# Two-layer gated transformer with global attention, banded attention and spatial mixing branches

A Trainium2 kernel in raw Bass, and a series of changes to it. Each change is traced through the code, then its result is given.

The kernel loops over two layers with `nc.Fori`, and in each layer every compute engine walks the same Python list `ORDER`, so the list fixes each engine's program order. Weights are split into high and low float32r parts in a ring of four slots: ACT writes `w_hi` and counts it in `hi_made`, Pool waits at `("split", n)` for n + 1 of `hi_made` before it makes the low part (in lines left out), and PE reads slots under `w_ready`. `bank_plan` assigns most PSUM stages to one or two of eight banks (`pt`, `pv` and `ot` use fixed banks 4 to 7); PE raises `filled`, the reading engine raises `drained`, and `begin` makes PE wait for the former holder's drain. DVE normalises and stages tiles, Pool computes inverse roots, and PE transposes the staged tiles for attention. Inside a layer, ordering across engines comes from explicit semaphores.

## The inputs

The reference program's inputs, by name, type and shape:

~~~text
x_prompt: float32 [1, 128, 1024]
x_sample: float32 [1, 512, 1024]
cache_a_k: float32 [1, 2, 128, 2, 64]
cache_a_v: float32 [1, 2, 128, 2, 64]
cache_b_k: float32 [1, 2, 128, 2, 64]
cache_b_v: float32 [1, 2, 128, 2, 64]
c: float32 [1, 1024]
c_ctx: float32 [1024]
w_mod: float32 [2, 1024, 3072]
b_mod: float32 [2, 3072]
w_in: float32 [2, 1024, 4096]
q_norm: float32 [2, 64]
k_norm: float32 [2, 64]
sink: float32 [2, 8]
sgu_g: float32 [2, 512]
sgu_b: float32 [2, 512]
w_spatial: float32 [2, 4, 128, 128]
b_spatial: float32 [2, 4, 128]
w_proj_a: float32 [2, 512, 1024]
w_proj_b: float32 [2, 512, 1024]
w_proj_c: float32 [2, 512, 1024]
w_gate: float32 [2, 1024, 3072]
b_gate: float32 [2, 3072]
w_out: float32 [2, 1024, 1024]
ln_g: float32 [2, 1024]
ln_b: float32 [2, 1024]
~~~

## The kernel

This version passes the check below. Parts that the changes do not touch are left out, as marked.

~~~python
from contextlib import ExitStack
import numpy as np
import concourse.bass as bass
from concourse import mybir
P = 128
F32 = mybir.dt.float32
F32R = mybir.dt.float32r
ALU = mybir.AluOpType
ACT = mybir.ActivationFunctionType
AX = mybir.AxisListType
D = 1024
DEPTH = 2
T = 5
TOK = T * P
HALF = TOK // 2
HD = 64
NKV = 2
GRP = 4
KT_D = D // P
BW = 512
KT_B = BW // P
COLS = 256
UK = 4
RAW = 3
RING = 4
EPS = 1e-6
ALPHA = (2 * DEPTH) ** 0.25
NEG = -1e30
CACHE = T
UNIT = 1024
BANKS = 8
IN_GROUPS = {"q_a": (0, 512), "kv_a": (512, 256), "g_a": (768, 512),
             "q_b": (1280, 512), "kv_b": (1792, 256), "g_b": (2048, 512),
             "u_c": (2560, 512), "v_c": (3072, 512), "g_c": (3584, 512)}
QUERY_TILES = (1, 2, 3, 4, 0)
HEADS = NKV * GRP
def key_slots(branch, tile):
    if tile == 0:
        return [(0, None)]
    if branch == "a":
        return [(s, None) for s in (1, 2, 3, 4, CACHE)]
    band = [(s, {-1: "before", 0: None, 1: "after"}[s - tile]) for s in (tile - 1, tile, tile + 1) if 1 <= s < T]
    return band + [(CACHE, None)]
def layer_order():
    order, units, split_units, uses, last_use = [], [], [], {}, {}
    waiting, turned = [], []
    def use(kind, index, rows, col, width):
        mine = []
        nk = UNIT // width
        for k0 in range(0, rows, nk):
            units.append((kind, index, k0, nk, col, width))
            mine.append(len(split_units))
            split_units.append(len(units) - 1)
        return mine
    def evacuate(n):
        ready = turned[:]
        del turned[:]
        for _ in range(min(n, len(waiting))):
            name, t = waiting.pop(0)
            order.append(("in", name, t))
            turned.append((name, t))
        for name, t in ready:
            br = name[-1]
            if name.startswith("kv"):
                order.append(("kt", br, t))
                if t == T - 1:
                    order.append(("kt", br, CACHE))
            if name.startswith("q"):
                order.extend([("qt", br, kv, t) for kv in range(NKV)])
    def dense(name, heavy):
        col, width = IN_GROUPS[name]
        mine = use("in", 0, KT_D, col, width)
        uses[name] = mine
        for n, u in enumerate(mine):
            order.append(("mm", name, n))
            last_use[u] = ("mm", name, n)
            if n == len(mine) - 1:
                evacuate(T)
                waiting.extend((name, t) for t in range(T))
            evacuate(1 if n < len(mine) - 1 else 2 if heavy else T)
    def flush():
        while waiting or turned:
            evacuate(T)
    def attention(br):
        n = HEADS * T
        order.extend([("s", br, 0), ("s", br, 1)])
        for i in range(n + 3):
            if i < n:
                order.append(("pt", br, i))
            if i + 2 < n:
                order.append(("s", br, i + 2))
            if 1 <= i <= n:
                order.append(("pv", br, i - 1))
            if i >= GRP + 1 and (i - 2) % GRP == GRP - 1:
                order.append(("ot", br, (i - 2) // GRP))
# ... lines 96 to 131 left out
    flush()
    for g in range(KT_B):
        order.append(("mix", g))
        if g:
            order.append(("ct", g - 1))
    order.append(("ct", KT_B - 1))
    gates(2)
    order.extend([("m", j) for j in range(KT_D - 2, KT_D)] + [("bc", 11)])
    uses["out0"] = use("out", 0, KT_D, 0, 512)
    uses["out1"] = use("out", 0, KT_D, 512, 512)
    for n, u in enumerate(uses["out0"]):
        order.append(("mm", "out0", n))
        last_use[u] = ("mm", "out0", n)
    order.extend([("out", 0, t) for t in range(T)] + [("out", 1, t) for t in range(T)])
    after = {}
    for n in range(RING, len(split_units)):
        after.setdefault(last_use[n - RING], []).append(n)
    for n, e in enumerate([("cols",), ("cols",), ("h", 3), ("h", 5), ("h", 7)][:RING]):
        after.setdefault(e, []).append(n)
    full = []
    for e in order:
        full.append(e)
        full.extend(("split", n) for n in after.get(e, []))
    return full, units, split_units, uses, last_use
ORDER, UNITS, SPLIT_UNITS, USES, LAST_USE = layer_order()
def bank_plan():
    place, former, count, holder = {}, {}, [0] * BANKS, [None] * BANKS
    taken, busy, clock = [-1] * BANKS, {}, 0
    def take(stage, banks, first=None, hold=False):
        nonlocal clock
        clock += 1
        if first is None:
            options = [b for b in range(0, BANKS, banks) if not any(b + i in busy.values() for i in range(banks))]
            first = min(options, key=lambda b: max(taken[b:b + banks]))
        if hold:
            busy[stage] = first
        place[stage] = (first, count[first])
        count[first] += 1
        former[stage] = sorted({holder[b] for b in range(first, first + banks)} - {None}, key=str)
        for b in range(first, first + banks):
            holder[b] = stage
            taken[b] = clock
    for e in ORDER:
        kind = e[0]
        busy.pop(e, None)
        if kind in ("mod", "bc", "kt", "qt"):
            take(e, 1)
        elif kind in ("cols", "h", "z", "y", "mix", "ct"):
            take(e, 2)
        elif kind == "mm" and e[2] == 0:
            for t in range(T):
                take(("out", 0, t) if e[1] == "out0" else ("in", e[1], t), 1, hold=True)
        elif kind == "out" and e[1] == 1:
            take(e, 1)
        elif kind == "s":
            take(e, 2, 2 * (e[2] % 2))
        elif kind == "ot":
            holder[6 + e[2] % 2] = e
    return place, former
PLACE, FORMER = bank_plan()
def build(nc, a, outs):
    with ExitStack() as ctx:
        def sb(name, shape, dt=F32):
            return ctx.enter_context(nc.sbuf_tensor(name, shape, dt))
        def sem(name):
            return ctx.enter_context(nc.semaphore(name))
        x = sb("x", [P, T, D])
        h_hi, h_lo = sb("h_hi", [P, KT_D, TOK], F32R), sb("h_lo", [P, KT_D, TOK], F32R)
        o_hi, o_lo = sb("o_hi", [P, KT_B, TOK], F32R), sb("o_lo", [P, KT_B, TOK], F32R)
# ... lines 201 to 223 left out
        nmr = sb("nmr", [P, T])
        with_eps = sb("with_eps", [P, 8])
        minus_half = sb("minus_half", [P, 8])
        ssq = sb("ssq", [P, 2, HEADS])
        rqk = sb("rqk", [P, 2, HEADS])
        top = sb("top", [P, 2 * GRP])
        neg_top = sb("neg_top", [P, 2 * GRP])
        psums = sb("psums", [P, 2 * GRP])
        psink = sb("psink", [P, 2 * GRP])
        rinv = sb("rinv", [P, 2, GRP])
        at0 = (nc.sbuf_base + 63) // 64 * 64
        MERGE = 20480
        ARENA = 59904
        sb("phase_memory", [P, (MERGE + ARENA + 64) // 4])
        def at(name, offset, shape, dt=F32):
            size = int(np.prod(shape[1:])) * 4
            assert offset + size <= MERGE + ARENA, name
            return nc.alloc_sbuf_tensor_at(name, shape, dt, offset=at0 + offset)
        merge = at("merge", 0, [P, KT_D, TOK])
        xn = at("xn", 0, [P, T, D])
        A0 = MERGE
        mod_rows = at("mod_rows", A0, [P, 2 * D])
        hf = at("hf", A0 + 10240, [P, 2, TOK])
        wsp_in = at("wsp_in", A0 + 16384, [P, KT_B, P])
        q_t = at("q_t", A0, [P, HEADS, TOK], F32R)
        k_hi = at("k_hi", A0 + 20480, [P, NKV, TOK + P], F32R)
        k_lo = at("k_lo", A0 + 26624, [P, NKV, TOK + P], F32R)
        vals = at("vals", A0 + 32768, [P, T, P])
        gate_br = at("gate_br", A0 + 35328, [P, T, BW])
        square = at("square", A0 + 45568, [P, 2, BW])
        rot_c = at("rot_c", A0 + 49664, [P, BW])
        rot_s = at("rot_s", A0 + 51712, [P, BW])
        q_st = at("q_st", A0 + 53760, [P, 3, BW])
        prob = at("prob", A0 + 45568, [P, 2, 5 * P])
        prob_t = at("prob_t", A0 + 50688, [P, 2, 5, P])
        og = at("og", A0 + 55808, [P, 2, COLS])
        vn = at("vn", A0, [P, T, BW])
        ug = at("ug", A0 + 10240, [P, T, BW])
        sgu_g = at("sgu_g", A0 + 20480, [P, BW])
        sgu_b = at("sgu_b", A0 + 22528, [P, BW])
        sg = at("sg", A0 + 45568, [P, 2, TOK])
        gy = at("gy", A0 + 50688, [P, 2, TOK])
        mod_raw = at("mod_raw", A0, [P, 2, UK, COLS])
        gate_bc = at("gate_bc", A0 + 8192, [P, 2, D])
        ln_g_bc = at("ln_g_bc", A0 + 16384, [P, D])
# ... lines 269 to 272 left out
        ps = ctx.enter_context(nc.psum_tensor("ps", [P, BANKS, 512], F32))
        def slot(b, banks=2):
            return ps[:, b:b + banks, :].rearrange("p b n -> p (b n)")
        loaded = sem("loaded")
# ... lines 277 to 299 left out
        og_ready, ot_full, ot_done = sem("og_ready"), sem("ot_full"), sem("ot_done")
        vn_in, vn_ready = sem("vn_in"), sem("vn_ready")
        mixed = sem("mixed")
        rows_ready = sem("rows_ready")
        gy_ready, merged = sem("gy_ready"), sem("merged")
        m_hi, m_ready = sem("m_hi"), sem("m_ready")
        y_done, nmr_ready, x_normed, x_scaled, x_done = (sem(n) for n in ("y_done", "nmr_ready", "x_normed", "x_scaled", "x_done"))
        state_out = sem("state_out")
        pe_step, act_step, dve_step, pool_step = (sem(n) for n in ("pe_step", "act_step", "dve_step", "pool_step"))
        final = sem("final")
        per_layer = [w_used, params, late, ends, *raw_full, mod_half, modg_in, hi_made, w_ready, *filled, *drained, var_ready,
                     rstd_ready, xn_ready, hh_ready, h_ready, wsp_ready, sq_ready, staged, t_hi, nm_ready,
                     sink_exp, p_turned, pt_a, pt_b, o_full, o_used, og_ready, ot_full, ot_done, vn_in, vn_ready,
                     mixed, rows_ready, gy_ready, merged, m_hi, m_ready, y_done, nmr_ready, x_normed, x_scaled,
                     x_done, state_out, pe_step, act_step, dve_step, pool_step]
        class Tally:
            def __init__(self, eng, step):
                self.eng, self.step, self.n = eng, step, {}
            def did(self, instruction, semaphore=None):
                s = semaphore or self.step
                instruction.then_inc(s, 1)
                self.n[s.name] = self.n.get(s.name, 0) + 1
                return s, self.n[s.name]
            def count(self, semaphore):
                return self.n.get(semaphore.name, 0)
        def wait_filled(eng, stage):
            s, k = PLACE[stage]
            eng.wait_ge(filled[s], k + 1)
            return s
        def wait_drained(eng, stage):
            s, k = PLACE[stage]
            eng.wait_ge(drained[s], k + 1)
        def raw_at(n):
            return n % RAW, 16 * (n // RAW + 1)
        with nc.Block() as block:
            @block.sync
            def _(sp):
                sp.dma_start(x[:, 0, :], a["x_prompt"][0]).then_inc(loaded, 16)
                for t in range(1, T):
                    sp.dma_start(x[:, t, :], a["x_sample"][0, (t - 1) * P:t * P, :]).then_inc(loaded, 16)
            @block.scalar
            def _(act):
                act.dma_start(c_in[:, 0, :], a["c_ctx"].rearrange("(j p) -> p j", p=P), allow_slow_non_contiguous=True).then_inc(setup, 16)
                act.dma_start(c_in[:, 1, :], a["c"][0].rearrange("(j p) -> p j", p=P), allow_slow_non_contiguous=True).then_inc(setup, 16)
                act.dma_start(rope[:, :, :, :], a["rope"]).then_inc(loaded, 16)
                act.wait_ge(setup, 32)
                act.wait_ge(consts, 1)
                act.activation(silu_c[:, :, 0:2], c_in[:, :, :].rearrange("p s j -> p j s"), ACT.Silu).then_inc(act_step, 1)
                act.wait_ge(act_step, 1)
            @block.gpsimd
            def _(pool):
                mine = [0]
                def step(ins):
                    mine[0] += 1
                    ins.then_inc(consts, 1)
                    pool.wait_ge(consts, mine[0])
                step(pool.memset(silu_c[:, :, :], 0.0))
                step(pool.memset(minus_half[:, :], -0.5))
# ... lines 358 to 371 left out
            def _(dve):
                dve.wait_ge(consts, 16)
                dve.tensor_copy(ident_r[:, :], ident[:, :]).then_inc(dve_step, 1)
                dve.tensor_copy(mask_r[:, :, :].rearrange("p s n -> p (s n)"), hf[:, 0, 0:2 * P]).then_inc(dve_step, 1)
                dve.wait_ge(dve_step, 2)
        with nc.Fori(0, DEPTH) as layer:
# ... lines 378 to 382 left out
            N_UNITS_MAIN = len(UNITS)
            def of_layer(name):
                src = a[name]
                return src[(bass.ds(layer, 1),) + (slice(None),) * (len(src.shape) - 1)]
            def unit_source(kind, index, k0, nk, col, width):
                w = w_of[(kind, index) if kind == "proj" else kind]
                rows = w[bass.ds(layer, 1), k0 * P:(k0 + nk) * P, col:col + width]
                return rows.rearrange("a (k p) n -> p (a k) n", p=P)
            with nc.Block() as block:
                def normalise(act, tally, t):
                    act.wait_ge(nmr_ready, t + 1)
                    tally.did(act.activation(x[:, t, :], x[:, t, :], ACT.Identity, bias=nmr[:, t:t + 1],
                                             scale=rstd[:, t:t + 1]), x_normed)
                def apply_ln_g(dve, did, t):
                    dve.wait_ge(x_normed, t + 1)
                    did(dve.tensor_tensor(x[:, t, :], x[:, t, :], ln_g_bc[:, :], ALU.mult), x_scaled)
                def add_ln_b(pool, did, t):
                    pool.wait_ge(x_scaled, t + 1)
                    did(pool.tensor_tensor(x[:, t, :], x[:, t, :], ln_b_bc[:, :], ALU.add), x_done)
                    if t == T - 1:
                        pool.wait_ge(x_done, T)
# ... lines 404 to 419 left out
                def _(pe):
                    tally = Tally(pe, pe_step)
                    def begin(stage):
                        for f in FORMER[stage]:
                            if f[0] == "ot":
                                pe.wait_ge(ot_done, TILE_NO[f[1:]] + 1)
                            else:
                                wait_drained(pe, f)
                        return PLACE[stage][0]
                    def split_product(out, st_hi, st_lo, mv_hi, mv_lo, start, stop):
                        pe.matmul(out, st_hi, mv_hi, start=start, stop=False)
                        pe.matmul(out, st_hi, mv_lo, start=False, stop=False)
                        return pe.matmul(out, st_lo, mv_hi, start=False, stop=stop)
                    def ring(u, k):
                        width = UNITS[SPLIT_UNITS[u]][5]
                        cols = slice(k * width, (k + 1) * width)
                        return w_hi[:, u % RING, cols], w_lo[:, u % RING, cols]
                    def tile_product(stage, u, k_first, ready):
                        _, _, _, nk, _, width = UNITS[SPLIT_UNITS[u]]
                        t, b = stage[2], PLACE[stage][0]
                        for k in range(nk):
                            kk = k_first + k
                            if ready is not None:
                                pe.wait_ge(ready, kk + 1)
                            wh, wl = ring(u, k)
                            tok = slice(t * P, (t + 1) * P)
                            last = split_product(ps[:, b, 0:width], h_hi[:, kk, tok], h_lo[:, kk, tok], wh, wl,
                                                 kk == 0, kk == KT_D - 1)
                        return last
# ... lines 449 to 464 left out
                    def channel_rows(stage, act_hi, act_lo, kt):
# ... lines 466 to 469 left out
                        for k in range(kt):
                            if j % 2 == 0 and k % UK == 0:
                                pe.wait_ge(w_ready, mine[k // UK] + 1)
                            wh, wl = ring(mine[k // UK], k % UK)
                            for part, (w, acts) in enumerate(((wh, act_hi), (wh, act_lo), (wl, act_hi))):
# ... lines 475 to 479 left out
                    for e in ORDER:
# ... lines 481 to 541 left out
                                else:
                                    src = k_st[:, k_buffer(t), kv, :, :]
                                last = pe.transpose(ps[:, s, kv * P:(kv + 1) * P],
                                                    src.rearrange("p d n -> p (d n)"), ident[:, :])
                            tally.did(last, filled[s])
                        elif kind == "qt":
                            _, br, kv, t = e
                            s = begin(e)
                            pe.wait_ge(staged, STAGED[("q", br, t)])
                            for hh in range(GRP):
                                head = kv * GRP + hh
                                last = pe.transpose(ps[0:HD, s, hh * P:(hh + 1) * P],
                                                    q_st[:, t % 3, head * HD:(head + 1) * HD], ident[:, :])
                            tally.did(last, filled[s])
                        elif kind == "s":
                            _, br, i = e
                            if i == 0:
                                for f in FORMER_OF_ATTENTION[br]:
                                    wait_drained(pe, f)
                            s = begin(e)
                            t, kv = QUERY_TILES[i // HEADS], i % HEADS // GRP
                            keys = key_slots(br, t)
                            q = q_t[:, i % HEADS, t * P:(t + 1) * P]
                            for col, width, src in key_runs(keys):
                                masks = [(n, m) for n, (_, m) in enumerate(keys) if m and col <= n * P < col + width]
# ... lines 567 to 575 left out
                        elif kind == "pt":
# ... lines 577 to 580 left out
                            if na:
                                pe.wait_ge(pt_a, na)
                            if nb:
                                pe.wait_ge(pt_b, nb)
                            first = pt_split(len(keys))
                            for n in range(len(keys)):
# ... lines 587 to 590 left out
                        elif kind == "pv":
# ... lines 592 to 594 left out
                            na, nb = PT_COUNT[(br, i)]
                            pe.wait_ge(pt_a, na + 1)
                            if len(keys) > pt_split(len(keys)):
                                pe.wait_ge(pt_b, nb + 1)
                            o = TILE_NO[(br, i // GRP)]
                            if hh == 0 and o >= 2:
                                pe.wait_ge(ot_done, o - 1)
                            for n, (ks, _) in enumerate(keys):
                                v = cache_v[:, "ab".index(br), kv * HD:(kv + 1) * HD] if ks == CACHE \
# ... lines 604 to 607 left out
                        elif kind == "ot":
                            o = TILE_NO[e[1:]]
                            pe.wait_ge(og_ready, o + 1)
                            for c in range(2):
                                last = pe.transpose(ps[:, 6 + o % 2, c * P:(c + 1) * P],
# ... lines 613 to 616 left out
                        elif kind == "y":
                            if e[2] == 0:
                                if e[1] < 2:
                                    pe.wait_ge(ot_done, TILE_NO[("ab"[e[1]], NKV * T - 1)] + 1)
                                else:
                                    for g in range(KT_B):
                                        wait_drained(pe, ("ct", g))
                            channel_rows(e, o_hi, o_lo, KT_B)
                        elif kind == "mix":
                            g = e[1]
                            s = begin(e)
                            pe.wait_ge(vn_ready, T)
                            pe.matmul(slot(s)[:, 0:4 * P], w_sp_t[:, g, :], vn[:, 0:4, g * P:(g + 1) * P],
                                      start=True, stop=True)
# ... lines 631 to 649 left out
                def _(act):
                    tally = Tally(act, act_step)
                    def load(sm, dst, src, by_element=False):
                        act.dma_start(dst, src, allow_slow_non_contiguous=by_element).then_inc(sm, 16)
                    load(params, b_mod_col[:, :], of_layer("b_mod")[:, 0:2 * D].rearrange("a (j p) -> p (a j)", p=P), True)
                    load(wsp_ready, wsp_in[:, :, :], of_layer("w_spatial").rearrange("a g p q -> p (a g) q"))
# ... lines 656 to 662 left out
                        keys = a[f"cache_{br}_k"][0, bass.ds(layer, 1)].rearrange("a p h d -> p (a h) d")
                        vs = a[f"cache_{br}_v"][0, bass.ds(layer, 1)].rearrange("a p h d -> p (a h d)")
                        for dup in range(2):
                            load(params, cache_k[:, n, :, dup, :], keys)
                        load(params, cache_v[:, n, :], vs)
                    load(params, b_gate_col[:, :], of_layer("b_gate").rearrange("a (j p) -> p (a j)", p=P), True)
                    load(params, b_sp_col[:, :], of_layer("b_spatial").rearrange("a g p -> p (a g)"), True)
                    def split_hi(n):
                        m = SPLIT_UNITS[n]
                        r, full = raw_at(m)
                        act.wait_ge(raw_full[r], full)
                        if n >= RING:
                            last = LAST_USE[n - RING]
                            if last in W_USED_NO:
                                act.wait_ge(w_used, W_USED_NO[last])
                            elif last[0] == "mm":
                                wait_filled(act, ("out", 0, T - 1) if last[1] == "out0" else ("in", last[1], T - 1))
                            else:
                                wait_filled(act, last)
                        tally.did(act.activation(w_hi[:, n % RING, :], raw[:, r, :], ACT.Copy), hi_made)
                    pt_b_done = 0
                    for e in ORDER:
                        kind = e[0]
                        if kind == "split":
                            split_hi(e[1])
                        elif kind == "mod" and e[1] >= 8:
                            g = e[1] - 8
                            if g < 3:
                                wait_filled(act, e)
                                for half in range(2):
                                    load(modg_in, mod_raw[:, half, :, :],
# ... lines 694 to 735 left out
                        elif kind == "s":
# ... lines 737 to 741 left out
                            if i >= 2:
                                act.wait_ge(p_turned, u - 1)
                            c = u % 8
                            tally.did(act.activation(prob[:, i % 2, 0:n], slot(s)[:, 0:n], ACT.Exp,
# ... lines 746 to 750 left out
                        elif kind == "pt":
# ... lines 752 to 754 left out
                            if nk > first:
                                u = UNIT_NO[(br, i)]
                                act.wait_ge(p_turned, u + 1)
                                if i >= 2:
                                    act.wait_ge(o_full, u - 1)
                                tally.did(act.activation(prob_t[:, i % 2, first:nk, :].rearrange("p k n -> p (k n)"),
                                                         ps[:, 5, 0:(nk - first) * P], ACT.Copy), pt_b)
                        elif kind == "ot":
                            _, br, j = e
                            o = TILE_NO[(br, j)]
                            t, kv = QUERY_TILES[j // NKV], j % NKV
                            act.wait_ge(ot_full, o + 1)
                            tally.did(act.activation(o_hi[:, 2 * kv:2 * kv + 2, t * P:(t + 1) * P],
                                                     ps[:, 6 + o % 2, 0:2 * P].rearrange("p (c n) -> p c n", c=2), ACT.Copy),
                                      t_hi)
                        elif kind == "z":
# ... lines 771 to 773 left out
                            if n >= 2:
                                wait_drained(act, ("y", (n - 2) // KT_D, (n - 2) % KT_D))
                            tally.did(act.activation(sg[:, j % 2, :].rearrange("p (b n) -> p b n", b=2),
                                                     ps[:, s:s + 2, 0:HALF], ACT.Sigmoid,
                                                     bias=b_gate_col[:, n:n + 1]), drained[s])
                            if r == 2 and j == 0:
                                for half in range(2):
                                    load(modg_in, mod_raw[:, half, :, :], unit_source("mod", 0, half * UK, UK, 8 * COLS, COLS))
                                load(ends, b_modg_bc[:, :], of_layer("b_mod")[:, 2 * D:3 * D].to_broadcast([P, D]))
                                load(ends, ln_g_bc[:, :], of_layer("ln_g").to_broadcast([P, D]))
                                load(ends, ln_b_bc[:, :], of_layer("ln_b").to_broadcast([P, D]))
                        elif kind == "ct":
                            g = e[1]
                            s = wait_filled(act, e)
                            tally.did(act.activation(o_hi[:, g, :], slot(s)[:, 0:TOK], ACT.Copy), t_hi)
                        elif kind == "m":
                            j = e[1]
                            act.wait_ge(merged, 2 * KT_D + j + 1 - KT_D)
                            if j == 0:
                                wait_filled(act, ("z", 2, KT_D - 1))
                            tally.did(act.activation(h_hi[:, j, :], merge[:, j, :], ACT.Copy), m_hi)
                        elif kind == "out" and e[1] == 1:
                            if e[2] >= 1:
                                normalise(act, tally, e[2] - 1)
                    normalise(act, tally, T - 1)
                    act.wait_ge(state_out, 64)
                @block.vector
                def _(dve):
                    tally = Tally(dve, dve_step)
                    did = tally.did
                    rstds = [0]
                    outs_seen = [0]
                    def after(token):
                        dve.wait_ge(*token)
                    def ask_rstd(instruction):
                        return did(instruction, var_ready)
                    def await_rstd():
                        rstds[0] += 1
                        dve.wait_ge(rstd_ready, rstds[0])
                    def moments(t, halves):
                        for n, src in enumerate(halves):
                            tok = did(dve.bn_stats(bn[:, t, n, :], src))
                        after(tok)
                        return dve.bn_aggr(mv[:, t, :], bn[:, t, 0:len(halves), :])
                    def drain(instruction, stage):
                        did(instruction, drained[PLACE[stage][0]])
                        wait_drained(dve, stage)
                    def rotate(dst, src, tab, heads, dup, stage):
                        half = HD // 2
                        rc = rot_c[:, 0:heads * HD].rearrange("p (h d) -> p h d", h=heads)
# ... lines 824 to 837 left out
                    def queries_or_keys(e, br, is_key):
                        _, _, t = e
                        s = wait_filled(dve, e)
                        heads = NKV if is_key else HEADS
                        src = ps[:, s, 0:heads * HD].rearrange("p (h d) -> p h d", h=heads)
                        if br == "a":
                            dve.wait_ge(sq_ready, SQ_NO[e] + 1)
                        if is_key and br == "b" and t == 0:
                            dve.wait_ge(state_out, 32)
                            for j in (KT_D - 2, KT_D - 1):
                                wait_drained(dve, ("y", 0, j))
                        if is_key:
                            did(dve.tensor_copy(vals[:, t, :], ps[:, s, P:2 * P]))
                            dst = k_st[:, k_buffer(t), :, :, :]
                        else:
                            dst = q_st[:, t % 3, :].rearrange("p (h d) -> p h d", h=heads)
                        if is_key and t >= 3:
                            wait_filled(dve, ("kt", br, t - 2))
                        if not is_key and t >= 3:
                            wait_filled(dve, ("qt", br, NKV - 1, t - 3))
                        stage = e
                        if tally.count(staged):
                            dve.wait_ge(staged, tally.count(staged))
                        if br == "a":
                            c = SQ_NO[e] % 2
                            ask_rstd(dve.tensor_reduce(ssq[:, c, 0:heads],
                                                       square[:, c, 0:heads * HD].rearrange("p (h d) -> p h d", h=heads),
                                                       axis=AX.X, op=ALU.add))
                            await_rstd()
                            flat = square[:, c, 0:heads * HD].rearrange("p (h d) -> p h d", h=heads)
                            drain(dve.tensor_tensor(flat, src, rqk[:, c, 0:heads].unsqueeze(2).to_broadcast([P, heads, HD]),
                                                    ALU.mult), e)
# ... lines 870 to 903 left out
                    for e in ORDER:
# ... lines 905 to 992 left out
                        elif kind == "pt":
                            _, br, i = e
                            first = pt_split(len(key_slots(br, QUERY_TILES[i // HEADS])))
                            u = UNIT_NO[(br, i)]
                            dve.wait_ge(p_turned, u + 1)
                            if i >= 2:
                                dve.wait_ge(o_full, u - 1)
                            did(dve.tensor_copy(prob_t[:, i % 2, 0:first, :].rearrange("p k n -> p (k n)"),
                                                ps[:, 4, 0:first * P]), pt_a)
                        elif kind == "pv" and e[2] % GRP == GRP - 1:
# ... lines 1003 to 1010 left out
                            if br == "b":
                                dve.wait_ge(sink_exp, u + 1 - SINK_FIRST)
                                after(did(dve.tensor_tensor(den, den, psink[:, c0:c0 + GRP], ALU.add)))
                            after(did(dve.reciprocal(ro, den)))
                            if o >= 2:
                                dve.wait_ge(ot_full, o - 1)
                            dve.wait_ge(o_full, u + 1)
                            dst = og[:, o % 2, :].rearrange("p (h d) -> p h d", h=GRP)
                            after(did(dve.tensor_tensor(dst, ps[:, 6 + o % 2, 0:COLS].rearrange("p (h d) -> p h d", h=GRP),
# ... lines 1020 to 1031 left out
                        elif kind == "y":
# ... lines 1033 to 1040 left out
                            else:
                                n = (r - 1) * KT_D + j
                                if n >= 2:
                                    dve.wait_ge(merged, n - 1)
                                did(dve.tensor_tensor(gy[:, j % 2, :].rearrange("p (b n) -> p b n", b=2), y, g2, ALU.mult),
                                    drained[s])
# ... lines 1047 to 1061 left out
                        elif kind == "m":
                            j = e[1]
                            dve.wait_ge(m_hi, j + 1)
                            did(dve.tensor_tensor(h_lo[:, j, :], merge[:, j, :], h_hi[:, j, :], ALU.subtract), m_ready)
                        elif kind == "out":
# ... lines 1067 to 1086 left out
                def _(pool):
# ... lines 1088 to 1090 left out
                    def root(out, src, eps):
                        asked[0] += 1
                        pool.wait_ge(var_ready, asked[0])
                        n = out.shape[-1]
                        pool.wait_ge(*did(pool.tensor_scalar(with_eps[:, 0:n], src, eps, None, ALU.add)))
                        did(pool.tensor_tensor(out, with_eps[:, 0:n], minus_half[:, 0:n], ALU.pow), rstd_ready)
                    root(rstd[:, :], rstd[:, :], EPS)
# ... lines 1098 to 1123 left out
            def _(sp):
                sp.dma_start(outs["y_prompt"][0], x[:, 0, :]).then_inc(final, 16)
                for t in range(1, T):
                    sp.dma_start(outs["y_sample"][0, (t - 1) * P:t * P, :], x[:, t, :]).then_inc(final, 16)
                sp.wait_ge(final, 16 * T)
def k_buffer(t):
    return 0 if t == 0 else 1 + (t - 1) % 2
def pt_split(n):
    return {1: 1, 3: 2, 4: 2, 5: 3}[n]
def key_runs(keys):
    runs = []
    for n, (s, _) in enumerate(keys):
        if runs and runs[-1][2] + runs[-1][1] == s * P and runs[-1][1] < 512:
            runs[-1][1] += P
        else:
            runs.append([n * P, P, s * P])
    return runs
# ... lines 1141 to 1170 left out
STAGED, SQ_NO, SQ_STAGED, T_HI_NO, UNIT_NO, TILE_NO, PT_COUNT, W_USED_NO, FORMER_OF_ATTENTION = numbers()
SINK_FIRST = UNIT_NO[("b", 0)]
PARAM_LOADS = 1 + 6 + 1 + 6 + 2
_INS = ['x_prompt', 'x_sample', 'cache_a_k', 'cache_a_v', 'cache_b_k', 'cache_b_v', 'c', 'c_ctx', 'w_mod', 'b_mod',
        'w_in', 'q_norm', 'k_norm', 'sink', 'sgu_g', 'sgu_b', 'w_spatial', 'b_spatial', 'w_proj_a', 'w_proj_b',
        'w_proj_c', 'w_gate', 'b_gate', 'w_out', 'ln_g', 'ln_b']
_OUTS = {"y_prompt": (1, P, D), "y_sample": (1, 4 * P, D), "state_a_k": (1, DEPTH, P, NKV, HD),
         "state_a_v": (1, DEPTH, P, NKV, HD), "state_b_k": (1, DEPTH, P, NKV, HD), "state_b_v": (1, DEPTH, P, NKV, HD)}
def rope_constants():
    grid_w, freqs, n = 64, HD // 4, 4 * P
    row = np.repeat(np.arange(n // grid_w, dtype=np.float32), grid_w)
    col = np.tile(np.arange(grid_w, dtype=np.float32), n // grid_w)
    inv = np.power(np.float32(10000.0), -np.arange(freqs, dtype=np.float32) / np.float32(freqs))
    ang = np.concatenate([row[:, None] * inv, col[:, None] * inv], axis=-1)
    c, s = np.cos(ang), np.sin(ang)
    both = np.stack([np.concatenate([c, c], -1), np.concatenate([-s, s], -1)], axis=1)
    return np.ascontiguousarray(both.reshape(4, P, 2, HD).transpose(1, 0, 2, 3)).astype(np.float32)
def kernel(**inputs):
# ... lines 1189 to 1193 left out
    for name in _INS:
        v = np.ascontiguousarray(inputs[name])
        arrays[f"in_{name}"] = v
        args[name] = nc.dram_tensor(f"in_{name}", v.shape, mybir.dt.from_np(v.dtype), kind="ExternalInput").ap()
    arrays["rope_table"] = rope_constants()
    args["rope"] = nc.dram_tensor("rope_table", (P, T - 1, 2, HD), F32, kind="ExternalInput").ap()
    for name, shape in _OUTS.items():
        outs[name] = nc.dram_tensor(name, shape, F32, kind="ExternalOutput").ap()
# ... lines 1202 to 1205 left out
~~~

## The check

Each version is built for the chip and then run in the instruction-level simulator with its race detector on. The run must end, and the outputs must be finite and agree with the reference within bounds. A version can fail by a data race (a PSUM bank conflict among them), a semaphore race, a deadlock, NaN or inf, wrong values, a read of memory that it has not written, or a refusal by the build. The simulator fills memory that was never written with NaN and refuses most reads of bytes that still belong to an earlier tile.

## Change 1, to the kernel above

~~~diff
--- before.py
+++ after.py
@@ -53,13 +53,13 @@
             split_units.append(len(units) - 1)
         return mine
     def evacuate(n):
-        ready = turned[:]
-        del turned[:]
         for _ in range(min(n, len(waiting))):
             name, t = waiting.pop(0)
             order.append(("in", name, t))
             turned.append((name, t))
-        for name, t in ready:
+    def turn(n):
+        for _ in range(min(n, len(turned))):
+            name, t = turned.pop(0)
             br = name[-1]
             if name.startswith("kv"):
                 order.append(("kt", br, t))
@@ -72,15 +72,19 @@
         mine = use("in", 0, KT_D, col, width)
         uses[name] = mine
         for n, u in enumerate(mine):
+            evacuate(3 if n == 0 else 1)
             order.append(("mm", name, n))
-            last_use[u] = ("mm", name, n)
-            if n == len(mine) - 1:
-                evacuate(T)
-                waiting.extend((name, t) for t in range(T))
-            evacuate(1 if n < len(mine) - 1 else 2 if heavy else T)
+            last_use[u] = ("mm", name, n) if u != mine[-1] else ("in", name, 1)
+            turn(2 if n == 0 else 1)
+        waiting.extend((name, t) for t in range(T))
+        if not heavy:
+            turn(T)
+            evacuate(T)
+            turned.clear()
     def flush():
         while waiting or turned:
-            evacuate(T)
+            evacuate(1)
+            turn(1)
     def attention(br):
         n = HEADS * T
         order.extend([("s", br, 0), ("s", br, 1)])
@@ -141,7 +145,7 @@
     uses["out1"] = use("out", 0, KT_D, 512, 512)
     for n, u in enumerate(uses["out0"]):
         order.append(("mm", "out0", n))
-        last_use[u] = ("mm", "out0", n)
+        last_use[u] = ("mm", "out0", n) if u != uses["out0"][-1] else ("out", 0, 1)
     order.extend([("out", 0, t) for t in range(T)] + [("out", 1, t) for t in range(T)])
     after = {}
     for n in range(RING, len(split_units)):
@@ -173,7 +177,9 @@
             taken[b] = clock
     for e in ORDER:
         kind = e[0]
-        busy.pop(e, None)
+        if e in busy:
+            clock += 1
+            taken[busy.pop(e)] = clock
         if kind in ("mod", "bc", "kt", "qt"):
             take(e, 1)
         elif kind in ("cols", "h", "z", "y", "mix", "ct"):
@@ -675,8 +681,8 @@
                             last = LAST_USE[n - RING]
                             if last in W_USED_NO:
                                 act.wait_ge(w_used, W_USED_NO[last])
-                            elif last[0] == "mm":
-                                wait_filled(act, ("out", 0, T - 1) if last[1] == "out0" else ("in", last[1], T - 1))
+                            elif last[0] in ("in", "out") and last[1] != 1:
+                                wait_filled(act, last[:2] + (T - 1,))
                             else:
                                 wait_filled(act, last)
                         tally.did(act.activation(w_hi[:, n % RING, :], raw[:, r, :], ACT.Copy), hi_made)
@@ -788,7 +794,7 @@
                             tally.did(act.activation(o_hi[:, g, :], slot(s)[:, 0:TOK], ACT.Copy), t_hi)
                         elif kind == "m":
                             j = e[1]
-                            act.wait_ge(merged, 2 * KT_D + j + 1 - KT_D)
+                            act.wait_ge(merged, KT_D + j + 1)
                             if j == 0:
                                 wait_filled(act, ("z", 2, KT_D - 1))
                             tally.did(act.activation(h_hi[:, j, :], merge[:, j, :], ACT.Copy), m_hi)
~~~

The change splits evacuation from the transposes that follow it, moves both around each product, keys the last unit's ring release to evacuated tile 1, and counts a bank's age from its release. Two things are to be checked: whether the splits stay in unit order in `ORDER`, as `hi_made` and `w_ready` count them, and whether `bank_plan` has an unheld bank for every `take`.

Let unit u end a group, so `("split", u + 4)` follows `("in", name, 1)`. A heavy group's tile 1 is issued by the next group's `evacuate(3 if n == 0 else 1)`, ahead of the product 0 that carries split u + 5. Any other input group issues it by its own `evacuate(T)`. Split u + 3 hangs on the product before. The splits stay in unit order. The release waits for tile `T - 1` filled; MATMULs complete in program order (the Trainium skill, TensorE page), so the slot's reads are over.

At product 0, three of the former five tiles have left `busy`: 2 held plus 5 new is 7 of 8 banks, leaving one for `kt` or `qt`. Four-unit groups issue 3 + 1 + 1 = 5 tiles and empty `waiting`. The two-unit `kv` groups lead their branches: the wait on entering branch b stands on `is_key and br == "b" and t == 0`. Age only ranks `options`.

A popped holder's evacuation stands earlier in `ORDER`. Key tile 3 needs `kt` 1, issued by the earlier `turn(2 ...)`; tile 4 needs `kt` 2, also earlier. No wait points forward.

Verdict: it passes the check.

Result: the version passed the check.

## Change 2, to the kernel above

~~~diff
--- before.py
+++ after.py
@@ -73,7 +73,7 @@
         uses[name] = mine
         for n, u in enumerate(mine):
             order.append(("mm", name, n))
-            last_use[u] = ("mm", name, n)
+            last_use[u] = ("mm", name, n) if u != mine[-1] else ("in", name, T - 1)
             if n == len(mine) - 1:
                 evacuate(T)
                 waiting.extend((name, t) for t in range(T))
~~~

The change records the last use of each input group's final weight unit as the evacuation of tile `T - 1` instead of the group's last product. Two things are to be checked: whether the `("split", n)` entries stand in `ORDER` in the unit order that `hi_made` and `w_ready` count, and whether the wait in `split_hi` covers the last read of the reused `w_hi` slot.

A heavy group ends with `evacuate(2)`, so its tiles 2 to 4 are issued behind the next group's products. Let its last unit be u. `("split", u + 4)` now follows `("in", name, T - 1)`, while `("split", u + 5)` follows the next group's product 0, ahead of tile 2. ACT adds one to `hi_made` per split: units 0 to u + 3 and unit u + 5 make u + 5. In unit order, Pool needs u + 6 for unit u + 5, and it stops.

`split_hi` waits for tile `T - 1` filled, the same stage that the `elif last[0] == "mm"` line names, so the slot itself is covered.

In branch a, Pool now never reaches `root` for tile 2. DVE stands in `await_rstd` and does not drain tile 2. Tiles 3 and 4 plus five new stages hold 7 of 8 banks, so tile 0's transpose takes tile 2's bank, and PE stops in `begin` on that drain. ACT reaches split u + 4 only past these transposes and past tile 4, whose square needs tile 2's slot, `SQ_NO[e] % 2`. The missing increment of `hi_made` never comes: a deadlock.

Verdict: it deadlocks.

Result: the version deadlocked.

~~~text
DeadlockException: Deadlock detected!
simulate(): machine quiescent with 24 timeline(s) still parked — deadlock:
  core 0 I-1054: parked on SemWait { wait: SyncWait { sync_type: semaphore, id: 125, ant_name: Some("drained4"), wait_mode: sem_ge_imm, wait_value: Some(4), wait_reg: None }, receive_overhead_ns: 12 }
  core 0 I-5930: parked on SemWait { wait: SyncWait { sync_type: semaphore, id: 117, ant_name: Some("filled4"), wait_mode: sem_ge_imm, wait_value: Some(5), wait_reg: None }, receive_overhead_ns: 8 }
  core 0 I-5932: parked on DeviceAcquire { device: Engine { engine: Activation, component: WAIT_STAGE }, role: OTHER, parts: DeviceParts { mask: 65535, mode: 0 } }
  core 0 I-5934: parked on DeviceAcquire { device: Engine { engine: Activation, component: WAIT_STAGE }, role: OTHER, parts: DeviceParts { mask: 65535, mode: 0 } }
[cut]
~~~

## Change 3, to the kernel above

~~~diff
--- before.py
+++ after.py
@@ -53,13 +53,8 @@
             split_units.append(len(units) - 1)
         return mine
     def evacuate(n):
-        ready = turned[:]
-        del turned[:]
-        for _ in range(min(n, len(waiting))):
-            name, t = waiting.pop(0)
-            order.append(("in", name, t))
-            turned.append((name, t))
-        for name, t in ready:
+        for name, t in turned[:]:
+            turned.remove((name, t))
             br = name[-1]
             if name.startswith("kv"):
                 order.append(("kt", br, t))
@@ -67,13 +62,17 @@
                     order.append(("kt", br, CACHE))
             if name.startswith("q"):
                 order.extend([("qt", br, kv, t) for kv in range(NKV)])
+        for _ in range(min(n, len(waiting))):
+            name, t = waiting.pop(0)
+            order.append(("in", name, t))
+            turned.append((name, t))
     def dense(name, heavy):
         col, width = IN_GROUPS[name]
         mine = use("in", 0, KT_D, col, width)
         uses[name] = mine
         for n, u in enumerate(mine):
             order.append(("mm", name, n))
-            last_use[u] = ("mm", name, n)
+            last_use[u] = ("mm", name, n) if u != mine[-1] else ("in", name, T - 1)
             if n == len(mine) - 1:
                 evacuate(T)
                 waiting.extend((name, t) for t in range(T))
@@ -141,7 +140,7 @@
     uses["out1"] = use("out", 0, KT_D, 512, 512)
     for n, u in enumerate(uses["out0"]):
         order.append(("mm", "out0", n))
-        last_use[u] = ("mm", "out0", n)
+        last_use[u] = ("mm", "out0", n) if n < 3 else ("out", 0, T - 1)
     order.extend([("out", 0, t) for t in range(T)] + [("out", 1, t) for t in range(T)])
     after = {}
     for n in range(RING, len(split_units)):
@@ -155,36 +154,31 @@
     return full, units, split_units, uses, last_use
 ORDER, UNITS, SPLIT_UNITS, USES, LAST_USE = layer_order()
 def bank_plan():
-    place, former, count, holder = {}, {}, [0] * BANKS, [None] * BANKS
-    taken, busy, clock = [-1] * BANKS, {}, 0
-    def take(stage, banks, first=None, hold=False):
-        nonlocal clock
-        clock += 1
+    place, former, count, holder, turn = {}, {}, [0] * BANKS, [None] * BANKS, 0
+    def take(stage, banks, first=None):
+        nonlocal turn
         if first is None:
-            options = [b for b in range(0, BANKS, banks) if not any(b + i in busy.values() for i in range(banks))]
-            first = min(options, key=lambda b: max(taken[b:b + banks]))
-        if hold:
-            busy[stage] = first
+            first = (turn + 1) // 2 * 2 % BANKS if banks == 2 else turn
+            turn = (first + banks) % BANKS
         place[stage] = (first, count[first])
         count[first] += 1
         former[stage] = sorted({holder[b] for b in range(first, first + banks)} - {None}, key=str)
         for b in range(first, first + banks):
             holder[b] = stage
-            taken[b] = clock
     for e in ORDER:
         kind = e[0]
-        busy.pop(e, None)
         if kind in ("mod", "bc", "kt", "qt"):
             take(e, 1)
         elif kind in ("cols", "h", "z", "y", "mix", "ct"):
             take(e, 2)
         elif kind == "mm" and e[2] == 0:
             for t in range(T):
-                take(("out", 0, t) if e[1] == "out0" else ("in", e[1], t), 1, hold=True)
+                take(("out", 0, t) if e[1] == "out0" else ("in", e[1], t), 1)
         elif kind == "out" and e[1] == 1:
             take(e, 1)
         elif kind == "s":
             take(e, 2, 2 * (e[2] % 2))
+            turn = 0
         elif kind == "ot":
             holder[6 + e[2] % 2] = e
     return place, former
@@ -233,7 +227,7 @@
         rinv = sb("rinv", [P, 2, GRP])
         at0 = (nc.sbuf_base + 63) // 64 * 64
         MERGE = 20480
-        ARENA = 59904
+        ARENA = 57856
         sb("phase_memory", [P, (MERGE + ARENA + 64) // 4])
         def at(name, offset, shape, dt=F32):
             size = int(np.prod(shape[1:])) * 4
@@ -253,7 +247,7 @@
         square = at("square", A0 + 45568, [P, 2, BW])
         rot_c = at("rot_c", A0 + 49664, [P, BW])
         rot_s = at("rot_s", A0 + 51712, [P, BW])
-        q_st = at("q_st", A0 + 53760, [P, 3, BW])
+        q_st = at("q_st", A0 + 53760, [P, 2, BW])
         prob = at("prob", A0 + 45568, [P, 2, 5 * P])
         prob_t = at("prob_t", A0 + 50688, [P, 2, 5, P])
         og = at("og", A0 + 55808, [P, 2, COLS])
@@ -551,7 +545,7 @@
                             for hh in range(GRP):
                                 head = kv * GRP + hh
                                 last = pe.transpose(ps[0:HD, s, hh * P:(hh + 1) * P],
-                                                    q_st[:, t % 3, head * HD:(head + 1) * HD], ident[:, :])
+                                                    q_st[:, t % 2, head * HD:(head + 1) * HD], ident[:, :])
                             tally.did(last, filled[s])
                         elif kind == "s":
                             _, br, i = e
@@ -672,13 +666,10 @@
                         r, full = raw_at(m)
                         act.wait_ge(raw_full[r], full)
                         if n >= RING:
-                            last = LAST_USE[n - RING]
-                            if last in W_USED_NO:
-                                act.wait_ge(w_used, W_USED_NO[last])
-                            elif last[0] == "mm":
-                                wait_filled(act, ("out", 0, T - 1) if last[1] == "out0" else ("in", last[1], T - 1))
+                            if LAST_USE[n - RING][0] == "mm":
+                                act.wait_ge(w_used, W_USED_NO[LAST_USE[n - RING]])
                             else:
-                                wait_filled(act, last)
+                                wait_filled(act, LAST_USE[n - RING])
                         tally.did(act.activation(w_hi[:, n % RING, :], raw[:, r, :], ACT.Copy), hi_made)
                     pt_b_done = 0
                     for e in ORDER:
@@ -850,11 +841,11 @@
                             did(dve.tensor_copy(vals[:, t, :], ps[:, s, P:2 * P]))
                             dst = k_st[:, k_buffer(t), :, :, :]
                         else:
-                            dst = q_st[:, t % 3, :].rearrange("p (h d) -> p h d", h=heads)
+                            dst = q_st[:, t % 2, :].rearrange("p (h d) -> p h d", h=heads)
                         if is_key and t >= 3:
                             wait_filled(dve, ("kt", br, t - 2))
-                        if not is_key and t >= 3:
-                            wait_filled(dve, ("qt", br, NKV - 1, t - 3))
+                        if not is_key and t >= 2:
+                            wait_filled(dve, ("qt", br, NKV - 1, t - 2))
                         stage = e
                         if tally.count(staged):
                             dve.wait_ge(staged, tally.count(staged))
~~~

The change assigns PSUM banks round-robin, issues transposes before evacuations, keys final-unit releases to tile `T - 1`, and cuts `q_st` to two buffers. Two things are to be checked: whether PE never waits in `begin` on a drain that itself depends on later PE work, and whether splits follow in `ORDER` the unit order that `hi_made` and `w_ready` count.

`take` now hands out banks in turn without looking at holders. The first heavy group's five tiles get banks b to b + 4. The next group's product 0 takes b + 5 to b + 9, which modulo 8 reuses the banks of tiles 0 and 1. The next `take`, for tile 0's transpose, gets b + 10, which is b + 2, tile 2's bank. `evacuate` now issues transposes before evacuations, so that transpose stands ahead of `("in", name, 2)` in `ORDER`.

PE stops in `begin`, waiting for tile 2's drain. GpSimd and DMA cannot reach PSUM (the Trainium skill, PSUM page), so ACT, DVE or both take the transposes out and stand at that one, waiting for PE to fill it. Behind it lie DVE's drain of tile 2 and, in branch a, ACT's square of tile 2, for which DVE waits (`sq_ready`) before that drain. The circle is closed.

The splits are a second fault. With u the group's last unit, split u + 4 follows tile `T - 1`, behind split u + 5. Pool needs u + 6 in `hi_made` and finds u + 5. PE meets the bank first, since its next products use units u + 2 and u + 3, already split.

Verdict: it deadlocks.

Result: the version deadlocked.

~~~text
DeadlockException: Deadlock detected!
simulate(): machine quiescent with 19 timeline(s) still parked — deadlock:
  core 0 I-1054: parked on SemWait { wait: SyncWait { sync_type: semaphore, id: 125, ant_name: Some("drained4"), wait_mode: sem_ge_imm, wait_value: Some(4), wait_reg: None }, receive_overhead_ns: 12 }
  core 0 I-5930: parked on SemWait { wait: SyncWait { sync_type: semaphore, id: 117, ant_name: Some("filled4"), wait_mode: sem_ge_imm, wait_value: Some(5), wait_reg: None }, receive_overhead_ns: 8 }
  core 0 I-5932: parked on DeviceAcquire { device: Engine { engine: Activation, component: WAIT_STAGE }, role: OTHER, parts: DeviceParts { mask: 65535, mode: 0 } }
  core 0 I-5934: parked on DeviceAcquire { device: Engine { engine: Activation, component: WAIT_STAGE }, role: OTHER, parts: DeviceParts { mask: 65535, mode: 0 } }
[cut]
~~~
